# A change to a kernel

A Trainium2 kernel in Tile. Each change is traced through the code before it is run; then its result is given, and at the end why.

## The inputs

From the reference program:

~~~python
D_MODEL = 1024
BATCH = 1
SEQ = 512
DEPTH = 1
HEAD_DIM = 64
V_DIM = 2 * HEAD_DIM
N_HEADS = D_MODEL // V_DIM
D_QK = 2 * N_HEADS * HEAD_DIM
D_V = N_HEADS * V_DIM
D_CONV = D_MODEL
CONV_WIDTH = 31
D_FF = 4 * D_MODEL
N_BRANCH = 2
N_MOD = 6
ROPE_THETA = 10000.0
Q_BLOCK = 128
EPS = 1e-6
D_IN = 2 * D_CONV + 2 * D_QK + D_V + N_BRANCH * D_MODEL
kernel_name = "hybrid_conformer_diffattn_block"
_first_inputs = setup_inputs
_narrow_inputs = setup_inputs
~~~

The reference program's inputs, by name, type and shape:

~~~text
x: float32 [1, 512, 1024]
c: float32 [1, 1024]
w_ada: float32 [1, 1024, 6144]
b_ada: float32 [1, 6144]
pre_norm1: float32 [1, 1024]
post_norm1: float32 [1, 1024]
w_in: float32 [1, 1024, 7168]
conv_w: float32 [1, 31, 1024]
conv_b: float32 [1, 1024]
conv_ln_g: float32 [1, 1024]
conv_ln_b: float32 [1, 1024]
conv_w_out: float32 [1, 1024, 1024]
conv_b_out: float32 [1, 1024]
lambda_q1: float32 [1, 64]
lambda_k1: float32 [1, 64]
lambda_q2: float32 [1, 64]
lambda_k2: float32 [1, 64]
head_norm: float32 [1, 128]
w_o: float32 [1, 1024, 1024]
pre_norm2: float32 [1, 1024]
post_norm2: float32 [1, 1024]
w_ff1: float32 [1, 1024, 4096]
w_ff2: float32 [1, 4096, 1024]
~~~

## The kernel

This version passes the check below.

~~~python
from contextlib import ExitStack
import numpy as np
import concourse.bass as bass
import concourse.tile as tile
from concourse import mybir
from concourse.masks import make_causal_mask, make_identity
from concourse._compat import with_exitstack
F32 = mybir.dt.float32
F32R = mybir.dt.float32r
BF16 = mybir.dt.bfloat16
AF = mybir.ActivationFunctionType
ALU = mybir.AluOpType
AX = mybir.AxisListType
P = 128
D = 1024
T = 512
KT = D // P
NTB = T // P
NH = 8
HD = 64
CW = 31
PAD = CW - 1
UW = 544
DFF = 4 * D
EPS = 1e-6
LAM_INIT = 0.2
NEG = -1e30
CFG = {'raw': 3, 'hi': 3, 'lo': 3, 'ahead': 1, 'araw': 1, 'qk': 10, 'vb': 3, 'plane': 5, 'dma_u': 3, 'dma_g': 1, 'dma_r': 3, 'dma_c': 0, 'dma_o': 0, 'dma_f1': 0, 'dma_f2': 0, 'dma_first': 1, 'r_u': 0.7, 'r_g': 0.65, 'r_p': 0.5, 'r_c1': 0.45, 'r_c': 0.4, 'd1': 2.0, 'd2': 0.8, 'd3': 0.8, 'evac': 200, 'mod_pe': ((0, 0), (0, 1)), 'wa': 6, 'f_dve': 1, 'wn': 1, 'tail': 2, 'co_att': 7, 'nsplit': 2, 'lag': 8, 'rope_dma': 1, 'ada_dma': 0, 'r_a': 0.15, 'rb': 1, 'tail0': 0, 'sc_dve': 1, 'deep': 1, 'alb': 2, 'h2_act': 0, 'fpre': 2, 'mod_wait': 1, 'pin_mod': 0, 'pin_aT': 0, 'pin_oT': 0, 'ada_rl': 0, 'av_copy': 1, 'nfore': 2, 'kfore': 4, 'wo_at': 5}
def r32(ap):
    return ap.bitcast(F32R)
def halves(n=2):
    return [slice(i * T, (i + 1) * T) for i in range(n)]
@with_exitstack
def block_kernel(ctx, tc, io, out):
    nc = tc.nc
    w_in, w_ada = io["w_in"][0], io["w_ada"][0]
    w_co, w_o, w_ff1, w_ff2 = io["conv_w_out"][0], io["w_o"][0], io["w_ff1"][0], io["w_ff2"][0]
    x_src = io["x"][0].rearrange("(b p) d -> b p d", p=P)
    out_v = out[0].rearrange("(b p) d -> b p d", p=P)
    const = ctx.enter_context(tc.tile_pool(name="const", bufs=1))
    planes = ctx.enter_context(tc.tile_pool(name="planes", bufs=1))
    wp = ctx.enter_context(tc.tile_pool(name="wp", bufs=1))
    tmp = ctx.enter_context(tc.tile_pool(name="tmp", bufs=1))
    ps = ctx.enter_context(tc.tile_pool(name="ps", bufs=1, space=bass.MemoryType.PSUM))
    def plane(name):
        return tmp.tile([P, T], F32, tag="plane", name=name, bufs=CFG["plane"])
    def small(name, n):
        return tmp.tile([P, n], F32, tag="small", name=name, bufs=16)
    def ps_proj(name):
        return ps.tile([P, T], F32, tag="pj", name=name, bufs=2)
    def ps_wide(name):
        return ps.tile([P, 2, T], F32, tag="s", name=name, bufs=2)
    def ps_t(name):
        return ps.tile([P, T], F32, tag="t", name=name)
    def ps_o(name):
        return ps.tile([P, T], F32, tag="o", name=name)
    p0_stack = ExitStack()
    p0 = p0_stack.enter_context(tc.tile_pool(name="p0", bufs=1))
    pa = p0.tile([P, P], F32, name="pa")
    pb = p0.tile([P, P], F32, name="pb")
    pc = p0.tile([8, P], F32, name="pc")
    nc.sync.dma_start(pc, io["c"].rearrange("o (r c) -> (o r) c", c=P))
    nc.scalar.dma_start(pa[0:48], io["b_ada"].rearrange("o (r c) -> (o r) c", c=P))
    nc.scalar.dma_start(pa[48:56], io["pre_norm1"].rearrange("o (r c) -> (o r) c", c=P))
    x_sb = p0.tile([P, NTB, D], F32, name="x_sb")
    ident = const.tile([P, P], F32, name="ident")
    make_identity(nc, ident)
    cs = const.tile([P, KT], F32, name="cs")
    pt = ps_t("c_t")
    nc.tensor.transpose(pt[:, 0:8], pc, ident[0:8, 0:8])
    silu = nc.scalar.activation(cs, pt[:, 0:8], AF.Silu)
    def load_wa(k0, n):
        was = []
        for base in (D, 0):
            wa = p0.tile([P, KT, CFG["wn"] * P], F32, tag="wa", name="wa", bufs=CFG["wa"])
            c0 = base + k0 * P
            nc.sync.dma_start(wa[:, :, 0:n], w_ada[:, c0:c0 + n].rearrange("(k p) c -> p k c", p=P))
            was.append(wa)
        return was
    wa_first = load_wa(0, P)
    for tb in range(NTB):
        nc.sync.dma_start(x_sb[:, tb], x_src[tb])
    one = const.tile([P, 1], F32, name="one")
    nc.vector.memset(one, 1.0)
    onesd = const.tile([P, P], F32, name="onesd")
    nc.vector.memset(onesd, 1.0 / D)
    mhalf = const.tile([P, 4], F32, name="mhalf")
    nc.vector.memset(mhalf, -0.5)
    mone = const.tile([P, 1], F32, name="mone")
    nc.vector.memset(mone, -1.0)
    epsc = const.tile([P, 1], F32, name="epsc")
    nc.vector.memset(epsc, EPS)
    identr = const.tile([P, P], F32, name="identr")
    maskr = const.tile([P, P], F32, name="maskr")
    pac = const.tile([P, 56], F32, name="pac")
    pbc = const.tile([P, 57], F32, name="pbc")
    bada1 = const.tile([P, 48], F32, name="bada1")
    cw = const.tile([P, KT, CW], F32, name="cw")
    s1, sh1, s2, sh2, g1, g2 = (const.tile([P, KT], F32, name=n) for n in ("s1", "sh1", "s2", "sh2", "g1", "g2"))
    hnc = const.tile([P, 1], F32, name="hnc")
    neglam = const.tile([P, 1], F32, name="neglam")
    bada = pac[:, 0:48]
    pre1 = pac[:, 48:56]
    conv_b, ln_g, ln_b, b_out, pre2, post1, post2 = (pbc[:, 8 * i:8 * i + 8] for i in range(7))
    def group(slot, name, width=T):
        w = UW if slot == "U" else T
        pairs = [None] * (KT // 2)
        def at(ct, sl=slice(0, width)):
            i = ct // 2
            if pairs[i] is None:
                pairs[i] = planes.tile([P, 2, w], F32, tag=f"{slot}{i}", name=f"{name}{i}")
            return pairs[i][:, ct % 2, sl]
        def pair(i):
            at(2 * i)
            return pairs[i]
        at.pair = pair
        return at
    U, ACC, GC, GA = group("U", "u", PAD + T), group("ACC", "acc"), group("GC", "gc"), group("GA", "ga")
    HH, HL = group("HH", "hh"), group("HL", "hl")
    def rstd_of(dst, ms):
        nc.gpsimd.tensor_scalar(ms[:, 0:1], ms[:, 0:1], ms[:, 1:2] if ms.shape[1] == 2 else 0.0, EPS, ALU.add, ALU.add)
        nc.gpsimd.tensor_tensor(dst, ms[:, 0:1], mhalf[:, 0:1], ALU.pow)
    nsplit = {}
    def sub_w(hi, lo, raw, kind):
        nc.scalar.copy(r32(hi), raw)
        n = nsplit[kind] = nsplit.get(kind, 0) + 1
        every = CFG.get("dma_" + kind, 0)
        if kind == "first" and n <= CFG["f_dve"]:
            every = 0
        if every == 1 or (every > 1 and n % every):
            nc.scalar.activation(r32(lo), raw, AF.Copy, scale=-1.0)
            nc.gpsimd.dma_start(r32(lo), raw, accum_op=ALU.add)
        else:
            vec.tensor_tensor(r32(lo), raw, hi, ALU.subtract)
    def raw_tile(shape, name):
        return wp.tile(shape, F32, tag="raw", name=f"raw_{name}", bufs=CFG["raw"])
    def split_w(raw, shape, name, kind):
        hi = wp.tile(shape, F32, tag="hi", name=f"hi_{name}", bufs=CFG["hi"])
        lo = wp.tile(shape, F32, tag="lo", name=f"lo_{name}", bufs=CFG["lo"])
        sub_w(hi, lo, raw, kind)
        return hi, lo
    def w_cols(w, col, name, kind):
        raw = raw_tile([P, KT, P], name)
        nc.sync.dma_start(raw, w[:, col:col + P].rearrange("(k p) c -> p k c", p=P))
        return split_w(raw, [P, KT, P], name, kind)
    def w_v(g, kk):
        raw = raw_tile([P, 4, 2 * P], "v")
        c0 = 4 * D + 2 * g * P
        nc.sync.dma_start(raw, w_in[kk * T:(kk + 1) * T, c0:c0 + 2 * P].rearrange("(k p) c -> p k c", p=P))
        return split_w(raw, [P, 4, 2 * P], "v", "r")
    def w_rows(w, k, name, kind):
        raw = raw_tile([P, D], name)
        nc.sync.dma_start(raw, w[k * P:(k + 1) * P])
        return split_w(raw, [P, D], name, kind)
    w_specs, w_ready = [], []
    def next_w():
        while w_specs and len(w_ready) <= CFG["ahead"]:
            fn, *args = w_specs.pop(0)
            w_ready.append(fn(*args))
        return w_ready.pop(0)
    plog = []
    def mm3(o, sh, sl, mh, ml, first, last):
        nc.tensor.matmul(o, r32(sh), r32(mh), start=first, stop=False)
        nc.tensor.matmul(o, r32(sh), r32(ml), start=False, stop=False)
        plog[:] = [nc.tensor.matmul(o, r32(sl), r32(mh), start=False, stop=last)]
    vlog = []
    class Front:
        def __getattr__(self, name):
            op = getattr(nc.vector, name)
            def call(*args, **kw):
                ins = op(*args, **kw)
                vlog.append(ins.ins if hasattr(ins, "ins") else ins)
                return ins
            return call
    class Beside:
        def __getattr__(self, name):
            op = getattr(nc.vector, name)
            def call(*args, **kw):
                lag = CFG["lag"]
                if lag < 0 or len(vlog) <= lag:
                    return op(*args, **kw)
                with tc.issue_after(vlog[-1 - lag]):
                    return op(*args, **kw)
            return call
    vec, bgv = Front(), Beside()
    def ins_of(ins):
        return ins.ins if hasattr(ins, "ins") else ins
    def behind(on=True):
        return tc.issue_after(ins_of(plog[-1])) if on and plog else ExitStack()
    clk = dict(t=0.0, bg=0.0, ada=0.0, rate=0.0, resume=0.0)
    att_q, bg_q, ada_q = [], [], []
    def tick(dt):
        clk["t"] += dt
        clk["bg"] += dt * clk["rate"]
        while bg_q and clk["bg"] >= 1.0:
            clk["bg"] -= 1.0
            if next(bg_q[0], "end") == "end":
                bg_q.pop(0)
        clk["ada"] += dt * CFG["r_a"]
        while ada_q and clk["ada"] >= 1.0:
            clk["ada"] -= 1.0
            if next(ada_q[0], "end") == "end":
                ada_q.pop(0)
        while att_q and clk["t"] >= clk["resume"]:
            d = next(att_q[0], None)
            if d is None:
                att_q.pop(0)
            else:
                clk["resume"] = clk["t"] + d
    def drain_att():
        while att_q:
            if next(att_q[0], None) is None:
                att_q.pop(0)
    def drain_bg(left=0):
        while ada_q and not left:
            if next(ada_q[0], "end") == "end":
                ada_q.pop(0)
        while len(bg_q) > left:
            if next(bg_q[0], "end") == "end":
                bg_q.pop(0)
    def proj(mh, ml, o):
        hi, lo = next_w()
        for k in range(KT):
            mm3(o, hi[:, k], lo[:, k], mh(k), ml(k), k == 0, k == KT - 1)
            tick(0.65)
    nfirst = 3
    for ct in range(nfirst, KT):
        w_specs += [(w_cols, w_in, ct * P, "ua", "u"), (w_cols, w_in, D + ct * P, "ub", "u")]
    for ct in range(KT):
        w_specs.append((w_cols, w_in, 6 * D + ct * P, "gate", "g"))
    for g in range(NH // 2):
        for c0 in (2 * D, 3 * D, 2 * D + T, 3 * D + T):
            w_specs.append((w_cols, w_in, c0 + g * P, "qk", "r"))
        w_specs += [(w_v, g, 0), (w_v, g, 1)]
    conv_gates = (4, 5, 6, 7, 0, 1, 2, 3)
    for ct in conv_gates:
        w_specs.append((w_cols, w_in, 5 * D + ct * P, "gate", "g"))
    for ct in range(KT):
        w_specs.append((w_cols, w_co, ct * P, "co", "c"))
    cwr = p0.tile([CW, D], F32, name="cwr")
    lamv = p0.tile([P, 4, HD], F32, name="lamv")
    pt = ps_t("pa_t")
    nc.tensor.transpose(pt[:, 0:56], pa[0:56], ident[0:56, 0:56])
    nc.vector.tensor_copy(pac, pt[:, 0:56])
    nc.vector.tensor_scalar(bada1, bada, 1.0, None, ALU.add)
    ssx = small("ssx", NTB)
    rsx = small("rsx", NTB)
    for tb in range(NTB):
        junk = p0.tile([P, D], BF16, tag="junk", name="junk")
        with tc.issue_after(silu.ins if hasattr(silu, "ins") else silu):
            nc.scalar.activation(junk, x_sb[:, tb], AF.Square, scale=D ** -0.5, accum_out=ssx[:, tb:tb + 1])
        rstd_of(rsx[:, tb:tb + 1], ssx[:, tb:tb + 1])
        nc.vector.tensor_scalar(x_sb[:, tb], x_sb[:, tb], rsx[:, tb:tb + 1], None, ALU.mult)
    grp_s = [ps_wide("g0"), ps_wide("g1")]
    grp = [ps_proj("g2"), ps_proj("g3"), grp_s[0][:, 0], grp_s[0][:, 1], grp_s[1][:, 0], grp_s[1][:, 1]]
    def first_chunk(k):
        raw = raw_tile([P, 2, nfirst * P], "f")
        rows = w_in[k * P:(k + 1) * P]
        nc.sync.dma_start(raw[:, 0], rows[:, 0:nfirst * P])
        nc.sync.dma_start(raw[:, 1], rows[:, D:D + nfirst * P])
        return split_w(raw, [P, 2, nfirst * P], "f", "first")
    for k0, nk in (((0, 1), (1, 1), (2, 2), (4, 2), (6, 2)) if CFG["wn"] == 2 else [(k, 1) for k in range(KT)]):
        n = nk * P
        was = load_wa(k0, n) if k0 else wa_first
        firsts = [first_chunk(k0 + j) for j in range(nk)]
        on_pe = [(k0, i) in CFG["mod_pe"] for i in range(2)]
        accs = [None if on_pe[i] else p0.tile([P, CFG["wn"] * P], F32, tag="acc", name="acc", bufs=4) for i in range(2)]
        for q in range(KT):
            for wa, acc in zip(was, accs):
                if acc is None:
                    continue
                if q == 0:
                    nc.vector.tensor_scalar(acc[:, 0:n], wa[:, 0, 0:n], cs[:, 0:1], None, ALU.mult)
                else:
                    nc.vector.scalar_tensor_tensor(acc[:, 0:n], wa[:, q, 0:n], cs[:, q:q + 1], acc[:, 0:n], ALU.mult, ALU.add)
        for j in range(nk):
            k = k0 + j
            po = ps_o("mod")
            js = slice(j * P, (j + 1) * P)
            for i in range(2):
                if on_pe[i]:
                    for q in range(KT):
                        nc.tensor.matmul(po[:, i:i + 1], was[i][:, q, js], cs[:, q:q + 1], start=q == 0, stop=q == KT - 1)
                else:
                    nc.tensor.matmul(po[:, i:i + 1], accs[i][:, js], one, start=True, stop=True)
            nc.vector.scalar_tensor_tensor(s1[:, k:k + 1], po[:, 0:1], bada1[:, 8 + k:9 + k], pre1[:, k:k + 1], ALU.add, ALU.mult)
            nc.vector.tensor_scalar(sh1[:, k:k + 1], po[:, 1:2], bada[:, k:k + 1], None, ALU.add)
            pt = ps_t("xT")
            for tb in range(NTB):
                nc.tensor.transpose(pt[:, tb * P:(tb + 1) * P], x_sb[:, tb, k * P:(k + 1) * P], ident)
            h = plane("h")
            nc.scalar.activation(r32(HH(k)), pt, AF.Identity, bias=sh1[:, k:k + 1], scale=s1[:, k:k + 1])
            nc.scalar.activation(h, pt, AF.Identity, bias=sh1[:, k:k + 1], scale=s1[:, k:k + 1])
            nc.vector.tensor_tensor(r32(HL(k)), h, HH(k), ALU.subtract)
            hi, lo = firsts[j]
            for i in range(2 * nfirst):
                sl = (slice(None), i % 2, slice((i // 2) * P, (i // 2 + 1) * P))
                mm3(grp[i], hi[sl], lo[sl], HH(k), HL(k), k == 0, k == KT - 1)
    for i, n in enumerate(("conv_b", "conv_ln_g", "conv_ln_b", "conv_b_out", "pre_norm2", "post_norm1", "post_norm2")):
        nc.sync.dma_start(pb[8 * i:8 * i + 8], io[n].rearrange("o (r c) -> (o r) c", c=P))
    nc.sync.dma_start(pb[56:57], io["head_norm"])
    nc.sync.dma_start(cwr, io["conv_w"][0])
    for i, n in enumerate(("lambda_q1", "lambda_q2", "lambda_k1", "lambda_k2")):
        nc.sync.dma_start(lamv[:, i], io[n][0].partition_broadcast(P))
    maskf = p0.tile([P, P], F32, name="maskf")
    make_causal_mask(nc, maskf, NEG)
    nc.vector.tensor_copy(r32(maskr), maskf)
    nc.vector.tensor_copy(r32(identr), ident)
    pt = ps_t("pb_t")
    nc.tensor.transpose(pt[:, 0:57], pb[0:57], ident[0:57, 0:57])
    nc.vector.tensor_copy(pbc, pt[:, 0:57])
    nc.vector.tensor_scalar(hnc, pbc[:, 56:57], (1.0 - LAM_INIT) * float(P) ** 0.5, None, ALU.mult)
    po = ps_o("cw_t")
    for ct in range(KT):
        nc.tensor.transpose(po[:, ct * CW:(ct + 1) * CW], cwr[:, ct * P:(ct + 1) * P], ident[0:CW, 0:CW])
    nc.vector.tensor_copy(cw, po[:, 0:KT * CW].rearrange("p (k c) -> p k c", c=CW))
    for i in range(KT // 2):
        nc.gpsimd.memset(U.pair(i)[:, :, 0:PAD], 0.0)
    lprod = p0.tile([P, 2, HD], F32, name="lprod")
    lsum = small("lsum", 2)
    nc.vector.tensor_tensor(lprod, lamv[:, 0:2], lamv[:, 2:4], ALU.mult)
    nc.vector.tensor_reduce(lsum, lprod, AX.X, ALU.add)
    lexp = small("lexp", 2)
    nc.scalar.activation(lexp, lsum, AF.Exp)
    nc.vector.tensor_tensor(neglam, lexp[:, 1:2], lexp[:, 0:1], ALU.subtract)
    nc.vector.tensor_scalar(neglam, neglam, -LAM_INIT, None, ALU.add)
    p0_stack.close()
    att_stack = ExitStack()
    ap_ = att_stack.enter_context(tc.tile_pool(name="att", bufs=1))
    cosT = ap_.tile([P, T], F32, name="cosT")
    sinT = ap_.tile([P, T], F32, name="sinT")
    nc.sync.dma_start(cosT, io["cos"])
    nc.sync.dma_start(sinT, io["sin"])
    u_done = [False] * KT
    def conv_steps():
        for c0 in range(0, KT, 2):
            for j in range(CW):
                for ct in (c0, c0 + 1):
                    while not u_done[ct]:
                        yield
                    src = U(ct, slice(j, j + T))
                    wcol = cw[:, ct, j:j + 1]
                    if j == 0:
                        nc.scalar.activation(ACC(ct), src, AF.Identity, bias=conv_b[:, ct:ct + 1], scale=wcol)
                    else:
                        bgv.scalar_tensor_tensor(ACC(ct), src, wcol, ACC(ct), ALU.mult, ALU.add)
                yield
    CH, CL = group("U", "ch"), group("ACC", "cl")
    def conv_norm():
        tot = plane("tot")
        bgv.tensor_tensor(tot, ACC(0), ACC(1), ALU.add)
        for ct in range(2, KT):
            bgv.tensor_tensor(tot, tot, ACC(ct), ALU.add)
            if ct % 2:
                yield
        mean = ap_.tile([P, T], F32, tag="rl", name="mean")
        pm = ps_t("mean")
        nc.tensor.matmul(pm, onesd, tot, start=True, stop=True)
        nc.scalar.copy(mean, pm)
        yield
        sqs = plane("sqs")
        for ct in range(KT):
            bgv.tensor_tensor(ACC(ct), ACC(ct), mean, ALU.subtract)
            if ct == 0:
                nc.scalar.activation(sqs, ACC(ct), AF.Square)
            else:
                sq = plane("sq")
                nc.scalar.activation(sq, ACC(ct), AF.Square)
                bgv.tensor_tensor(sqs, sqs, sq, ALU.add)
            yield
        pv = ps_t("var")
        nc.tensor.matmul(pv, onesd, sqs, start=True, stop=True)
        rl = ap_.tile([P, T], F32, tag="rl", name="rl")
        nc.scalar.activation(rl, pv, AF.Sqrt, bias=epsc)
        for i in range(4):
            bgv.reciprocal(rl[:, i * P:(i + 1) * P], rl[:, i * P:(i + 1) * P])
        yield
        for c0 in range(0, KT, 2):
            zs = [plane("z"), plane("z")]
            for ct, z in zip((c0, c0 + 1), zs):
                bgv.tensor_tensor(z, ACC(ct), rl, ALU.mult)
                nc.scalar.activation(z, z, AF.Silu, bias=ln_b[:, ct:ct + 1], scale=ln_g[:, ct:ct + 1])
            for ct, z in zip((c0, c0 + 1), zs):
                nc.scalar.copy(r32(CH(ct)), z)
                bgv.tensor_tensor(r32(CL(ct)), z, CH(ct), ALU.subtract)
            yield
    def ada_cols(base, half, dst):
        col = base * D + half * T
        if CFG["ada_dma"]:
            acc = wp.tile([P, T], F32, tag="ada", name="ada")
            for q in range(KT):
                raw = acc if q == 0 else wp.tile([P, T], F32, tag="araw", name="raw_a", bufs=CFG["araw"])
                nc.sync.dma_start(raw, w_ada[q * P:(q + 1) * P, col:col + T])
                nc.scalar.activation(raw, raw, AF.Copy, scale=cs[:, q:q + 1])
                if q:
                    nc.gpsimd.dma_start(acc, raw, accum_op=ALU.add)
                yield
        else:
            acc = plane("ada") if base == 5 or not CFG["ada_rl"] else ap_.tile([P, T], F32, tag="rl", name="ada")
            for q in range(0, KT, 2):
                raw = wp.tile([P, 2, T], F32, tag="araw", name="raw_a", bufs=CFG["araw"])
                nc.sync.dma_start(raw, w_ada[q * P:(q + 2) * P, col:col + T].rearrange("(k p) c -> p k c", p=P))
                for i in range(2):
                    if q + i == 0:
                        bgv.tensor_scalar(acc, raw[:, 0], cs[:, 0:1], None, ALU.mult)
                    else:
                        bgv.scalar_tensor_tensor(acc, raw[:, i], cs[:, q + i:q + i + 1], acc, ALU.mult, ALU.add)
                yield
        for _ in range(CFG["mod_wait"]):
            yield
        with behind(CFG["pin_mod"]):
            po = ps_t("modc")
            for i in range(4):
                nc.tensor.transpose(po[:, i * P:(i + 1) * P], acc[:, i * P:(i + 1) * P], ident)
        sl = slice(half * 4, half * 4 + 4)
        b = bada[:, base * 8 + half * 4:base * 8 + half * 4 + 4]
        bgv.tensor_reduce(dst[:, sl], po.rearrange("p (k c) -> p k c", c=P), AX.X, ALU.add)
        bgv.tensor_tensor(dst[:, sl], dst[:, sl], b, ALU.add)
    def modulations():
        for base, dst in ((4, s2), (3, sh2), (2, g1)):
            for half in range(2):
                yield from ada_cols(base, half, dst)
        bgv.scalar_tensor_tensor(s2, s2, 1.0, pre2, ALU.add, ALU.mult)
        bgv.tensor_tensor(g1, g1, post1, ALU.mult)
    def gate_mod():
        for half in range(2):
            yield from ada_cols(5, half, g2)
        bgv.tensor_tensor(g2, g2, post2, ALU.mult)
    def gate_rows(cols, slot):
        rows = post.tile([P, 2, T], F32, tag=slot, name=f"rows_{slot}")
        for half in range(2):
            dg = plane("diag")
            for i in range(4):
                ct = half * 4 + i
                vec.tensor_scalar(dg[:, i * P:(i + 1) * P], ident, cols[:, ct:ct + 1], float(D), ALU.mult, ALU.mult)
            po = ps_t("rows")
            nc.tensor.matmul(po, onesd, dg, start=True, stop=True)
            nc.scalar.copy(rows[:, half], po)
        return rows
    bg_q += [conv_steps(), conv_norm()]
    ada_q.append(modulations())
    def glu(ct, pa_, pb_):
        sg = plane("sg")
        with tc.high_priority(offset=CFG["evac"]):
            nc.scalar.activation(sg, pb_, AF.Sigmoid)
            vec.tensor_tensor(U(ct, slice(PAD, PAD + T)), pa_, sg, ALU.mult)
        u_done[ct] = True
    for ct in range(nfirst):
        glu(ct, grp[2 * ct], grp[2 * ct + 1])
    clk["rate"] = CFG["r_u"]
    for ct in range(nfirst, KT):
        o = ps_wide("uab")
        proj(HH, HL, o[:, 0])
        proj(HH, HL, o[:, 1])
        glu(ct, o[:, 0], o[:, 1])
    def gate(dst, ct):
        o = ps_proj("gate")
        proj(HH, HL, o)
        with tc.high_priority(offset=CFG["evac"]):
            nc.scalar.activation(dst(ct), o, AF.Sigmoid)
    def rope_a(is_q, name):
        o = ps_proj(name)
        proj(HH, HL, o)
        f, sw = plane("qf"), plane("qs")
        with tc.high_priority(offset=CFG["evac"]):
            evac = nc.scalar.activation(f, o, AF.Copy, scale=HD ** -0.5 if is_q else 1.0)
        vec.tensor_tensor(sw, f, sinT, ALU.mult)
        vec.tensor_tensor(f, f, cosT, ALU.mult)
        for b in range(4):
            s = (b ^ 1) * 32
            nc.gpsimd.dma_start(f[b * 32:(b + 1) * 32], sw[s:s + 32], accum_op=ALU.add)
        return is_q, name, f, evac
    def rope_b(g, part, after):
        is_q, name, f, _ = part
        def qk(n):
            return ap_.tile([P, T], F32, tag="qk", name=f"{name}_{n}", bufs=CFG["qk"])
        A, B = slice(0, HD), slice(HD, P)
        hi, lo = plane(f"{name}hi"), plane(f"{name}lo")
        with tc.issue_after(after) if CFG["rb"] else ExitStack():
            nc.scalar.copy(r32(hi), f)
        vec.tensor_tensor(r32(lo), f, hi, ALU.subtract)
        t0, t1 = qk("t0"), qk("t1")
        if is_q:
            for t, half in ((t0, A), (t1, B)):
                nc.scalar.dma_start(t[A], hi[half])
            for t, half in ((t0, A), (t1, B)):
                nc.sync.dma_start(t[B], lo[half])
            return t0, t1
        i = 2 * (1 - g % 2) + int(name[1]) - 1
        kl = planes.tile([P, 2, T], F32, tag=f"GC{i}", name=f"kl{i}")
        for t, half in ((t0, A), (t1, B)):
            for rows in (A, B):
                nc.scalar.dma_start(t[rows], hi[half])
        for j, half in enumerate((A, B)):
            for rows in (A, B):
                nc.sync.dma_start(kl[rows, j], lo[half])
        return t0, t1, kl
    def v_tiles(g, between):
        hl = [next_w(), next_w()]
        vts = [ap_.tile([P, NTB, 2 * P], F32, tag="v", name="vt", bufs=CFG["vb"]) for j in range(2)]
        for b0 in (0, 2):
            o = ps_proj("v")
            for i in range(2):
                sl = slice((b0 + i) * P, (b0 + i + 1) * P)
                for k in range(KT):
                    hi, lo = hl[k // 4]
                    mm3(o[:, i * 2 * P:(i + 1) * 2 * P], HH(k, sl), HL(k, sl), hi[:, k % 4], lo[:, k % 4], k == 0, k == KT - 1)
                    tick(0.33)
            ov = o.rearrange("p (b j c) -> p b j c", j=2, c=P)
            for j in range(2):
                vh, vl = vts[j][:, b0:b0 + 2, 0:P], vts[j][:, b0:b0 + 2, P:]
                with tc.high_priority(offset=CFG["evac"]):
                    evac = nc.scalar.copy(r32(vh), ov[:, :, j])
                    vec.tensor_tensor(r32(vl), ov[:, :, j], vh, ALU.subtract)
            if b0 == 0:
                last = between(ins_of(evac))
        return vts, last
    tails = []
    def heads(g, q, kk, vts):
        units = [(j, qb) for j in range(2) for qb in range(NTB)]
        probs, acc = {}, {}
        def scores(j, qb):
            n = (qb + 1) * P
            qs = slice(qb * P, n)
            if qb == 0:
                acc[j] = [small("l", 2 * NTB), None]
            lsm = acc[j][0]
            s = ps_wide("s")
            for b in range(2):
                qt, kt, kl = q[b][j], kk[b][j], kk[b][2]
                o = s[:, b, 0:n]
                nc.tensor.matmul(o, r32(qt[:, qs]), r32(kt[:, 0:n]), start=True, stop=False)
                nc.tensor.matmul(o, r32(qt[:, qs]), r32(kl[:, j, 0:n]), start=False, stop=False)
                nc.tensor.matmul(s[:, b, qs], r32(identr), r32(maskr), start=False, stop=True)
            nm = small("nm", 2)
            vec.tensor_reduce(nm, s[:, :, 0:n], AX.X, ALU.max, negate=True)
            p = [ap_.tile([P, T], F32, tag=f"p{b}", name=f"p{b}", bufs=2 - b) for b in range(2)]
            for b in (1, 0):
                nc.scalar.activation(p[b][:, 0:n], s[:, b, 0:n], AF.Exp, bias=nm[:, b:b + 1],
                                     accum_out=lsm[:, b * NTB + qb:b * NTB + qb + 1])
            f, r1 = small("f", 1), small("r1", 1)
            nc.gpsimd.tensor_tensor(r1, lsm[:, NTB + qb:NTB + qb + 1], mone, ALU.pow)
            vec.scalar_tensor_tensor(f, lsm[:, qb:qb + 1], neglam, r1, ALU.mult, ALU.mult)
            vec.scalar_tensor_tensor(p[0][:, 0:n], p[1][:, 0:n], f, p[0][:, 0:n], ALU.mult, ALU.add)
            probs[j, qb] = p[0]
        def turn(j, qb):
            n = (qb + 1) * P
            a = probs[j, qb]
            pt = ps_t("aT")
            with behind(CFG["pin_aT"]):
                for kb in range(qb + 1):
                    ks = slice(kb * P, (kb + 1) * P)
                    nc.tensor.transpose(pt[:, ks], a[:, ks], ident)
            ah = ap_.tile([P, T], F32, tag="ah", name="ah", bufs=2)
            al = ap_.tile([P, T], F32, tag="al", name="al", bufs=CFG["alb"])
            nc.scalar.copy(r32(ah[:, 0:n]), pt[:, 0:n])
            vec.tensor_tensor(r32(al[:, 0:n]), pt[:, 0:n], ah[:, 0:n], ALU.subtract)
            probs[j, qb] = ah, al
        def weigh(j, qb):
            if qb == 0:
                acc[j][1] = ps_o("av")
            po = acc[j][1]
            ah, al = probs.pop((j, qb))
            v = vts[j]
            o = po[:, qb % 2 * 2 * P:(qb % 2 + 1) * 2 * P]
            for kb in range(qb + 1):
                ks = slice(kb * P, (kb + 1) * P)
                nc.tensor.matmul(o, r32(ah[:, ks]), r32(v[:, kb]), start=kb == 0, stop=False)
            for kb in range(qb + 1):
                ks = slice(kb * P, (kb + 1) * P)
                nc.tensor.matmul(o[:, 0:P], r32(al[:, ks]), r32(v[:, kb, 0:P]), start=False, stop=kb == qb)
        def out_part(j, qb):
            po = acc[j][1]
            if qb == 0:
                acc[j] += [ap_.tile([P, T], F32, tag="on", name="on", bufs=2), small("ss", NTB)]
            on, ss = acc[j][2:]
            if qb % 2 == 0:
                return
            o2 = on[:, (qb - 1) * P:(qb + 1) * P].rearrange("p (b c) -> p b c", c=P)
            p2 = po.rearrange("p (b h c) -> p b h c", b=2, c=P)
            nc.scalar.copy(o2, p2[:, :, 1])
            vec.tensor_tensor(o2, p2[:, :, 0], o2, ALU.add)
            for b in (qb - 1, qb):
                junk = ap_.tile([P, P], BF16, tag="junk", name="junk3")
                nc.scalar.activation(junk, on[:, b * P:(b + 1) * P], AF.Square, accum_out=ss[:, b:b + 1])
        def norm(j):
            lsm, po, on, ss = acc[j]
            l2 = small("l2", NTB)
            vec.tensor_tensor(l2, lsm[:, 0:NTB], lsm[:, 0:NTB], ALU.mult)
            vec.scalar_tensor_tensor(l2, l2, P * EPS, ss, ALU.mult, ALU.add)
            rs = small("rs", NTB)
            nc.gpsimd.tensor_tensor(rs, l2, mhalf, ALU.pow)
            tails.append((2 * g + j, on, rs))
        def scale_out():
            h, on, rs = tails[0]
            v = on.rearrange("p (b c) -> p b c", c=P)
            vec.tensor_tensor(v, v, rs.unsqueeze(2).broadcast_to([P, NTB, P]), ALU.mult)
        def turn_back():
            h, on, rs = tails.pop(0)
            pt = ps_t("oT")
            with behind(CFG["pin_oT"]):
                for qb in range(NTB):
                    qs = slice(qb * P, (qb + 1) * P)
                    nc.tensor.transpose(pt[:, qs], on[:, qs], ident)
            vec.scalar_tensor_tensor(GA(h), pt, hnc, GA(h), ALU.mult, ALU.mult)
        nu, deep = len(units), CFG["deep"]
        scores(*units[0])
        yield CFG["d2"]
        for i in range(nu + deep):
            if i + 1 < nu:
                scores(*units[i + 1])
                yield CFG["d1"]
            if i < nu:
                turn(*units[i])
                yield CFG["d2"]
            if i < deep:
                continue
            u = units[i - deep]
            weigh(*u)
            out_part(*u)
            if u[1] == NTB - 1:
                norm(u[0])
            elif tails and u[1] == min(CFG["tail0"], CFG["tail"]):
                scale_out()
            if tails and u[1] == CFG["tail"]:
                turn_back()
            yield CFG["d3"]
        if g == NH // 2 - 1:
            scale_out()
            yield CFG["d1"]
            turn_back()
    clk["rate"] = CFG["r_g"]
    for ct in range(KT):
        gate(GA, ct)
    for g in range(NH // 2):
        clk["rate"] = CFG["r_p"]
        qk, part = [], None
        for is_q, name in ((True, "q1"), (False, "k1"), (True, "q2"), (False, "k2")):
            nxt = rope_a(is_q, name)
            if part:
                qk.append(rope_b(g, part, ins_of(nxt[3])))
            part = nxt
        vts, k2 = v_tiles(g, lambda after: rope_b(g, part, after))
        q1, k1, q2 = qk
        drain_att()
        att_q.append(heads(g, (q1, q2), (k1, k2), vts))
    clk["rate"] = CFG["r_c1"]
    for ct in conv_gates:
        gate(GC, ct)
    drain_bg()
    clk["rate"] = CFG["r_c"]
    YH, YL = group("GC", "yh"), group("GA", "yl")
    post = None
    WOH, WOL = [], []
    def load_wo():
        k = len(WOH)
        pool, th, tl = (planes, f"HH{k}", f"HL{k}") if k < 4 else (post, f"a{k - 4}", f"b{k - 4}")
        WOH.append(pool.tile([P, D], F32, tag=th, name="woh"))
        WOL.append(pool.tile([P, D], F32, tag=tl, name="wol"))
        raw = raw_tile([P, D], "wo")
        nc.sync.dma_start(raw, w_o[k * P:(k + 1) * P])
        sub_w(WOH[k], WOL[k], raw, "o")
    def merge(i):
        ys = []
        for ct in (2 * i, 2 * i + 1):
            ys.append(plane("y"))
            vec.tensor_tensor(ys[-1], GC(ct), GA(ct), ALU.add)
        for ct, y in zip((2 * i, 2 * i + 1), ys):
            nc.scalar.copy(r32(YH(ct)), y)
            vec.tensor_tensor(r32(YL(ct)), y, YH(ct), ALU.subtract)
    def end_attention():
        drain_att()
        drain_bg()
        att_stack.close()
        return ctx.enter_context(tc.tile_pool(name="post", bufs=1))
    for ct in range(KT):
        if ct == CFG["co_att"]:
            post = end_attention()
        o = ps_proj("yc")
        proj(CH, CL, o)
        with tc.high_priority(offset=CFG["evac"]):
            vec.scalar_tensor_tensor(GC(ct), o, b_out[:, ct:ct + 1], GC(ct), ALU.add, ALU.mult)
        if ct % 2 and ct < KT - 1:
            merge(ct // 2)
        if CFG["wo_at"] <= ct < CFG["wo_at"] + 4:
            load_wo()
    if post is None:
        post = end_attention()
    merge(KT // 2 - 1)
    while len(WOH) < KT:
        load_wo()
    x2 = [post.tile([P, 2, T], F32, tag=f"x{tb}", name=f"x2{tb}") for tb in range(NTB)]
    def X(i):
        return x2[i // 2][:, i % 2]
    for tb in range(NTB):
        nc.sync.dma_start(x2[tb].rearrange("p h c -> p (h c)"), x_src[tb])
    G1 = gate_rows(g1, "g1r")
    for c in range(DFF // P):
        w_specs.append((w_cols, w_ff1, c * P, "ff1", "f1"))
    nkf = DFF // P
    nend = 8
    for c in range(nkf - nend):
        w_specs.append((w_rows, w_ff2, c, "ff2", "f2"))
    def residual(tb, hv, gr):
        ss = small("ss2", 2)
        ts = []
        for i in range(2):
            junk = plane("junk2")
            nc.scalar.activation(junk, hv[i], AF.Square, scale=D ** -0.5, accum_out=ss[:, i:i + 1])
            t = plane("t")
            vec.tensor_tensor(t, hv[i], gr[:, i], ALU.mult)
            ts.append(t)
        rs = small("rs2", 1)
        rstd_of(rs, ss)
        for i in range(2):
            xs = X(2 * tb + i)
            vec.scalar_tensor_tensor(xs, ts[i], rs, xs, ALU.mult, ALU.add)
    H2H, H2L = group("U", "h2h"), group("ACC", "h2l")
    def second_norm(tb):
        ss = small("ss3", 2)
        for i in range(2):
            junk = plane("junk3")
            nc.scalar.activation(junk, X(2 * tb + i), AF.Square, scale=D ** -0.5, accum_out=ss[:, i:i + 1])
        rs = small("rs3", 1)
        rstd_of(rs, ss)
        tsl = slice(tb * P, (tb + 1) * P)
        for i in range(2):
            xn = plane("xn")
            vec.tensor_scalar(xn, X(2 * tb + i), rs, None, ALU.mult)
            pt = ps_t("x2T") if i == 0 else ps_o("x2T")
            h = plane("h2")
            for q in range(4):
                qs = slice(q * P, (q + 1) * P)
                nc.tensor.transpose(pt[:, qs], xn[:, qs], ident)
            for q in range(4):
                ct = 4 * i + q
                qs = slice(q * P, (q + 1) * P)
                if i == CFG["h2_act"]:
                    nc.scalar.activation(h[:, qs], pt[:, qs], AF.Identity, bias=sh2[:, ct:ct + 1], scale=s2[:, ct:ct + 1])
                else:
                    vec.tensor_scalar(h[:, qs], pt[:, qs], s2[:, ct:ct + 1], sh2[:, ct:ct + 1], ALU.mult, ALU.add)
            for q in range(2):
                pi = 2 * i + q
                src = h[:, 2 * q * P:2 * (q + 1) * P].rearrange("p (q c) -> p q c", c=P)
                nc.scalar.copy(r32(H2H.pair(pi)[:, :, tsl]), src)
                vec.tensor_tensor(r32(H2L.pair(pi)[:, :, tsl]), src, H2H.pair(pi)[:, :, tsl], ALU.subtract)
    def y_part(o, tb, k0, k1):
        tsl = slice(tb * P, (tb + 1) * P)
        for half, hs in enumerate(halves()):
            for k in range(k0, k1):
                mm3(o[:, half], YH(k, tsl), YL(k, tsl), WOH[k][:, hs], WOL[k][:, hs], k == 0, k == KT - 1)
    nfore = CFG["nfore"]
    os_ = [ps_wide("y") for _ in range(nfore)]
    for tb in range(nfore):
        y_part(os_[tb], tb, 0, CFG["kfore"])
    for tb in range(NTB):
        if tb < nfore:
            o = os_[tb]
            y_part(o, tb, CFG["kfore"], KT)
        else:
            o = ps_wide("y")
            y_part(o, tb, 0, KT)
        residual(tb, (o[:, 0], o[:, 1]), G1)
        second_norm(tb)
    F0, F1 = group("HH", "f0"), group("HL", "f1")
    F2 = [None] * KT
    def fplane(c):
        if c < 16:
            return F0(c) if c < 8 else F1(c - 8)
        i = (c - 16) // 2
        if F2[i] is None:
            F2[i] = post.tile([P, 2, T], F32, tag=f"{'ab'[i // 4]}{i % 4}", name="f2")
        return F2[i][:, c % 2]
    def f_split(c, fh, fl):
        nc.scalar.copy(r32(fh), fplane(c))
        vec.tensor_tensor(r32(fl), fplane(c), fh, ALU.subtract)
    f_ready = []
    def f_next(c):
        fh, fl = plane("fh"), plane("fl")
        f_split(c, fh, fl)
        f_ready.append((fh, fl))
        return f_ready
    (ada_q if CFG["ada_dma"] else bg_q).append(gate_mod())
    clk["rate"] = 0.2
    for c in range(DFF // P):
        o = ps_proj("ff1")
        hi, lo = next_w()
        spans = ((0, 3 * P), (3 * P, T)) if c < CFG["nsplit"] else ((0, T),)
        for a, b in spans:
            for k in range(KT):
                mm3(o[:, a:b], hi[:, k], lo[:, k], H2H(k, slice(a, b)), H2L(k, slice(a, b)), k == 0, k == KT - 1)
                if c > 3:
                    tick(0.65)
        r = plane("r")
        nc.scalar.activation(r, o, AF.Relu)
        nc.scalar.activation(fplane(c), r, AF.Square)
        if c == DFF // P - 3:
            drain_bg()
            G2 = gate_rows(g2, "g1r")
            for c0 in range(CFG["fpre"]):
                f_next(c0)
    sa, sb = ps_wide("f0"), ps_wide("f1")
    fo = [(sa[:, 0], sa[:, 1]), (sb[:, 0], sb[:, 1]), (ps_t("f4"), ps_o("f5")), (ps_proj("f6"), ps_proj("f7"))]
    for c in range(nkf - nend):
        hi, lo = next_w()
        fh, fl = f_ready.pop(0) if f_ready else f_next(c).pop(0)
        for tb in range(NTB):
            tsl = slice(tb * P, (tb + 1) * P)
            for half, hs in enumerate(halves()):
                mm3(fo[tb][half], fh[:, tsl], fl[:, tsl], hi[:, hs], lo[:, hs], c == 0, False)
    LA, LB = group("ACC", "la"), group("U", "lb")
    FH, FL = group("HH", "fh"), group("HL", "fl")
    W2H = [planes.tile([P, D], F32, tag=f"{'GC' if i < 4 else 'GA'}{i % 4}", name="w2h") for i in range(nend)]
    def lo_plane(i, half):
        q = 2 * (i % 4) + half
        return LA(q) if i < 4 else LB(q)
    for i in range(nend):
        c = nkf - nend + i
        raw = raw_tile([P, D], "w2")
        nc.sync.dma_start(raw, w_ff2[c * P:(c + 1) * P])
        nc.scalar.copy(r32(W2H[i]), raw)
        for half, hs in enumerate(halves()):
            vec.tensor_tensor(r32(lo_plane(i, half)), raw[:, hs], W2H[i][:, hs], ALU.subtract)
        f_split(c, FH(i), FL(i))
    for tb in range(NTB):
        tsl = slice(tb * P, (tb + 1) * P)
        for half, hs in enumerate(halves()):
            for i in range(nend):
                mm3(fo[tb][half], FH(i, tsl), FL(i, tsl), W2H[i][:, hs], lo_plane(i, half), False, i == nend - 1)
        residual(tb, fo[tb], G2)
        for half, hs in enumerate(halves()):
            nc.sync.dma_start(out_v[tb][:, hs], X(2 * tb + half))
_INS = ["x", "c", "w_ada", "b_ada", "pre_norm1", "post_norm1", "w_in", "conv_w", "conv_b", "conv_ln_g",
        "conv_ln_b", "conv_w_out", "conv_b_out", "lambda_q1", "lambda_k1", "lambda_q2", "lambda_k2",
        "head_norm", "w_o", "pre_norm2", "post_norm2", "w_ff1", "w_ff2"]
def rope_tables():
    half = HD // 2
    inv = np.float32(10000.0) ** (-np.arange(0, HD, 2, dtype=np.float32) / np.float32(HD))
    ang = inv[:, None] * np.arange(T, dtype=np.float32)[None, :]
    cos, sin = np.cos(ang), np.sin(ang)
    return np.concatenate([cos] * 4), np.concatenate([sin, -sin] * 2)
def build(arrays):
    import concourse.bacc as _bacc
    nc = _bacc.Bacc("TRN2", target_bir_lowering=False, num_devices=1)
    io = {}
    for n, a in arrays.items():
        io[n.removeprefix("in_").removesuffix("_dram")] = nc.dram_tensor(
            n, a.shape, mybir.dt.from_np(a.dtype), kind="ExternalInput").ap()
    out = nc.dram_tensor("out_0_dram", (1, T, D), F32, kind="ExternalOutput").ap()
    with tile.TileContext(nc) as tc:
        block_kernel(tc, io, out)
    return nc
def kernel(**inputs):
    from concourse.bass_utils import run_bass_kernel_spmd as _run
    arrays = {f"in_{n}_dram": np.ascontiguousarray(np.asarray(inputs[n])) for n in _INS}
    arrays["in_cos_dram"], arrays["in_sin_dram"] = rope_tables()
    nc = build(arrays)
    r = _run(nc, [arrays], core_ids=[0])
    return r.results[0]["out_0_dram"]
~~~

## The check

Each version is built for the chip and then run in the instruction-level simulator with its race detector on. The run must end, and the outputs must be finite and agree with the reference within bounds. A version can fail by a data race, a semaphore race, a deadlock, NaN or inf, wrong values, a read of memory that it has not written, or a refusal by the build. The simulator fills memory that was never written with NaN and refuses most reads of bytes that still belong to an earlier tile. Tile gives a tile its slot at its first write; tiles of one tag take their slots in the order in which the code first writes them, while other ready work may be reordered; a deadlock over slots is found when the kernel is built.

## Change 1, to the kernel above

~~~diff
--- before.py
+++ after.py
@@ -25,7 +25,7 @@
 EPS = 1e-6
 LAM_INIT = 0.2
 NEG = -1e30
-CFG = {'raw': 3, 'hi': 3, 'lo': 3, 'ahead': 1, 'araw': 1, 'qk': 10, 'vb': 3, 'plane': 5, 'dma_u': 3, 'dma_g': 1, 'dma_r': 3, 'dma_c': 0, 'dma_o': 0, 'dma_f1': 0, 'dma_f2': 0, 'dma_first': 1, 'r_u': 0.7, 'r_g': 0.65, 'r_p': 0.5, 'r_c1': 0.45, 'r_c': 0.4, 'd1': 2.0, 'd2': 0.8, 'd3': 0.8, 'evac': 200, 'mod_pe': ((0, 0), (0, 1)), 'wa': 6, 'f_dve': 1, 'wn': 1, 'tail': 2, 'co_att': 7, 'nsplit': 2, 'lag': 8, 'rope_dma': 1, 'ada_dma': 0, 'r_a': 0.15, 'rb': 1, 'tail0': 0, 'sc_dve': 1, 'deep': 1, 'alb': 2, 'h2_act': 0, 'fpre': 2, 'mod_wait': 1, 'pin_mod': 0, 'pin_aT': 0, 'pin_oT': 0, 'ada_rl': 0, 'av_copy': 1, 'nfore': 2, 'kfore': 4, 'wo_at': 5}
+CFG = {'raw': 3, 'hi': 3, 'lo': 3, 'ahead': 1, 'araw': 1, 'qk': 10, 'vb': 3, 'plane': 5, 'dma_u': 3, 'dma_g': 1, 'dma_r': 3, 'dma_c': 0, 'dma_o': 0, 'dma_f1': 0, 'dma_f2': 0, 'dma_first': 1, 'r_u': 0.7, 'r_g': 0.65, 'r_p0': 0.7, 'r_p': 0.5, 'r_c': 0.4, 'd1': 2, 'd2': 0.6, 'd3': 0.6, 'evac': 200, 'mod_pe': ((0, 0), (0, 1)), 'wa': 6, 'f_dve': 1, 'wn': 1, 'tail': 2, 'co_att': 7, 'nsplit': 2, 'lag': 8, 'rope_dma': 1, 'ada_dma': 0, 'r_a': 0.15, 'rb': 1, 'tail0': 0, 'sc_dve': 1, 'deep': 1, 'alb': 2, 'h2_act': 0, 'fpre': 2, 'mod_wait': 1, 'pin_mod': 0, 'pin_aT': 0, 'pin_oT': 0, 'ada_rl': 0, 'av_copy': 1, 'nfore': 2, 'kfore': 4, 'wo_at': 5}
 def r32(ap):
     return ap.bitcast(F32R)
 def halves(n=2):
@@ -86,8 +86,6 @@
     nc.vector.memset(onesd, 1.0 / D)
     mhalf = const.tile([P, 4], F32, name="mhalf")
     nc.vector.memset(mhalf, -0.5)
-    mone = const.tile([P, 1], F32, name="mone")
-    nc.vector.memset(mone, -1.0)
     epsc = const.tile([P, 1], F32, name="epsc")
     nc.vector.memset(epsc, EPS)
     identr = const.tile([P, P], F32, name="identr")
@@ -227,14 +225,11 @@
     for ct in range(nfirst, KT):
         w_specs += [(w_cols, w_in, ct * P, "ua", "u"), (w_cols, w_in, D + ct * P, "ub", "u")]
     for ct in range(KT):
-        w_specs.append((w_cols, w_in, 6 * D + ct * P, "gate", "g"))
+        w_specs += [(w_cols, w_in, 5 * D + ct * P, "gate", "g"), (w_cols, w_in, 6 * D + ct * P, "gate", "g")]
     for g in range(NH // 2):
         for c0 in (2 * D, 3 * D, 2 * D + T, 3 * D + T):
             w_specs.append((w_cols, w_in, c0 + g * P, "qk", "r"))
         w_specs += [(w_v, g, 0), (w_v, g, 1)]
-    conv_gates = (4, 5, 6, 7, 0, 1, 2, 3)
-    for ct in conv_gates:
-        w_specs.append((w_cols, w_in, 5 * D + ct * P, "gate", "g"))
     for ct in range(KT):
         w_specs.append((w_cols, w_co, ct * P, "co", "c"))
     cwr = p0.tile([CW, D], F32, name="cwr")
@@ -332,6 +327,7 @@
     nc.sync.dma_start(cosT, io["cos"])
     nc.sync.dma_start(sinT, io["sin"])
     u_done = [False] * KT
+    conv_at = [0, 0]
     def conv_steps():
         for c0 in range(0, KT, 2):
             for j in range(CW):
@@ -344,6 +340,7 @@
                         nc.scalar.activation(ACC(ct), src, AF.Identity, bias=conv_b[:, ct:ct + 1], scale=wcol)
                     else:
                         bgv.scalar_tensor_tensor(ACC(ct), src, wcol, ACC(ct), ALU.mult, ALU.add)
+                conv_at[:] = [c0 // 2, j]
                 yield
     CH, CL = group("U", "ch"), group("ACC", "cl")
     def conv_norm():
@@ -438,7 +435,7 @@
             nc.scalar.copy(rows[:, half], po)
         return rows
     bg_q += [conv_steps(), conv_norm()]
-    ada_q.append(modulations())
+    (ada_q if CFG["ada_dma"] else bg_q).append(modulations())
     def glu(ct, pa_, pb_):
         sg = plane("sg")
         with tc.high_priority(offset=CFG["evac"]):
@@ -453,11 +450,13 @@
         proj(HH, HL, o[:, 0])
         proj(HH, HL, o[:, 1])
         glu(ct, o[:, 0], o[:, 1])
-    def gate(dst, ct):
-        o = ps_proj("gate")
-        proj(HH, HL, o)
-        with tc.high_priority(offset=CFG["evac"]):
-            nc.scalar.activation(dst(ct), o, AF.Sigmoid)
+    clk["rate"] = CFG["r_g"]
+    for ct in range(KT):
+        for dst in (GC, GA):
+            o = ps_proj("gate")
+            proj(HH, HL, o)
+            with tc.high_priority(offset=CFG["evac"]):
+                nc.scalar.activation(dst(ct), o, AF.Sigmoid)
     def rope_a(is_q, name):
         o = ps_proj(name)
         proj(HH, HL, o)
@@ -482,18 +481,19 @@
         t0, t1 = qk("t0"), qk("t1")
         if is_q:
             for t, half in ((t0, A), (t1, B)):
-                nc.scalar.dma_start(t[A], hi[half])
+                nc.sync.dma_start(t[A], hi[half])
             for t, half in ((t0, A), (t1, B)):
                 nc.sync.dma_start(t[B], lo[half])
             return t0, t1
-        i = 2 * (1 - g % 2) + int(name[1]) - 1
-        kl = planes.tile([P, 2, T], F32, tag=f"GC{i}", name=f"kl{i}")
+        b = int(name[1]) - 1
+        print("conv at", g, name, conv_at)
+        kl = planes.tile([P, 2, UW], F32, tag=f"U{b}", name=f"kl{b}")
         for t, half in ((t0, A), (t1, B)):
             for rows in (A, B):
-                nc.scalar.dma_start(t[rows], hi[half])
+                nc.sync.dma_start(t[rows], hi[half])
         for j, half in enumerate((A, B)):
             for rows in (A, B):
-                nc.sync.dma_start(kl[rows, j], lo[half])
+                nc.sync.dma_start(kl[rows, j, 0:T], lo[half])
         return t0, t1, kl
     def v_tiles(g, between):
         hl = [next_w(), next_w()]
@@ -538,9 +538,9 @@
             for b in (1, 0):
                 nc.scalar.activation(p[b][:, 0:n], s[:, b, 0:n], AF.Exp, bias=nm[:, b:b + 1],
                                      accum_out=lsm[:, b * NTB + qb:b * NTB + qb + 1])
-            f, r1 = small("f", 1), small("r1", 1)
-            nc.gpsimd.tensor_tensor(r1, lsm[:, NTB + qb:NTB + qb + 1], mone, ALU.pow)
-            vec.scalar_tensor_tensor(f, lsm[:, qb:qb + 1], neglam, r1, ALU.mult, ALU.mult)
+            f = small("f", 1)
+            vec.reciprocal(f, lsm[:, NTB + qb:NTB + qb + 1])
+            vec.scalar_tensor_tensor(f, lsm[:, qb:qb + 1], neglam, f, ALU.mult, ALU.mult)
             vec.scalar_tensor_tensor(p[0][:, 0:n], p[1][:, 0:n], f, p[0][:, 0:n], ALU.mult, ALU.add)
             probs[j, qb] = p[0]
         def turn(j, qb):
@@ -629,11 +629,8 @@
             scale_out()
             yield CFG["d1"]
             turn_back()
-    clk["rate"] = CFG["r_g"]
-    for ct in range(KT):
-        gate(GA, ct)
     for g in range(NH // 2):
-        clk["rate"] = CFG["r_p"]
+        clk["rate"] = CFG["r_p"] if g else CFG["r_p0"]
         qk, part = [], None
         for is_q, name in ((True, "q1"), (False, "k1"), (True, "q2"), (False, "k2")):
             nxt = rope_a(is_q, name)
@@ -644,10 +641,7 @@
         q1, k1, q2 = qk
         drain_att()
         att_q.append(heads(g, (q1, q2), (k1, k2), vts))
-    clk["rate"] = CFG["r_c1"]
-    for ct in conv_gates:
-        gate(GC, ct)
-    drain_bg()
+    drain_bg(1)
     clk["rate"] = CFG["r_c"]
     YH, YL = group("GC", "yh"), group("GA", "yl")
     post = None
~~~

### Trace

1. The diff in order.
 - CFG: drops `r_c1`, adds `r_p0` 0.7, sets d2 and d3 to 0.6.
 - `mone` is removed.
 - `w_specs`: GC and GA gate columns are interleaved before the qk/v weights; the late `conv_gates` specs go.
 - `conv_at` and a `print`: Python only.
 - `modulations()` moves from `ada_q` to `bg_q`, third after `conv_steps()` and `conv_norm()`.
 - Gates: GC and GA are both computed before attention, tag `pj`.
 - `rope_b`: q and k DMAs go to `nc.sync`; `kl` moves from tags GC0..GC3 to U0/U1, shape [P, 2, UW], columns 0:T used.
 - `scores`: `r1` goes and `vec.reciprocal` writes `f`.
 - Group loop: rate is `r_p0` for g = 0; the late gate loop goes; `drain_bg(1)` replaces `drain_bg()`.

2. Names and weights. `mone` was read only in the removed `pow` line and `r_c1` only in the removed rate line. `w_specs` order is u, (5D, 6D) pairs, then per group qk×4 and v×2, then co. The calls of `next_w()` follow that: `for dst in (GC, GA)` takes 5D into GC and 6D into GA. The weights match.

3. `vec.reciprocal(f, lsm[:, NTB + qb:...])` reads the `accum_out` of the b = 1 Exp and writes an SBUF [P,1]; the next op reads `f` as a pointer scalar and input. The Trainium skill's VectorE page warns that a same-engine read of a [P,1] result needs a semaphore; these are Tile accesses on named tiles, and Tile tracks RAW dependencies. Legal and ordered.

4. GC tags. GC is now written before attention, and `kl` no longer occupies GC. `YH` takes the tags after the `GC` reads in `merge`. Nothing else claims them in between, so this closes.

5. `drain_bg(1)` leaves at most one generator, `modulations()`; `conv_norm` is exhausted before `proj(CH, CL, o)`. `end_attention` calls `drain_bg()`, so s2, sh2 and g1 are finished before `G1 = gate_rows(g1, "g1r")`. Closed.

6. Shape and bytes for `kl`: [P, 2, 544] equals U's pair; 0:512 is written in both planes and both partition halves, and scores read `kl[:, j, 0:n]`, n ≤ 512. Every byte read has a writer.

7. Tags U0/U1 have three tenants: U, `kl`, and `CH = group("U", "ch")`. Does a conv read of U(0..3) follow the first `kl`? Count `bg_q` steps. U projections: 10 × 8 × 0.65 = 52, times 0.7 = 36.4. Gates: 16 × 5.2 = 83.2, times 0.65 = 54.08. Sum 90.48 at the start of g = 0. `conv_steps` yields 31 per pair: pair 0 is steps 1–31, pair 1 is 32–62, pair 2 is 63–93, pair 3 is 94–124. No `u_done` stall occurs: u(3) is ready at clock 10.4 and pair 1 begins near 45.7; u(7) is ready at 52, before step 94.

8. In g = 0 each `rope_a` adds 3.64: q1 94.12, k1 97.76, q2 101.40; then `rope_b` of k1 takes U0. k2 reaches 105.04 and half of v adds 3.70 (108.74), where k2 takes U1. U0 and U1 had their last conv reads by step 62. That side is safe.

9. Where do the CH tiles come in code order? Call 125 ends `conv_steps` and costs a credit. `conv_norm` then yields at ct = 3, 5, 7 (126–128), after the mean (129), eight times for the squares (130–137), after the variance (138), then once per CH pair: CH pair 0 at step 139, pair 1 at 140, pair 2 at 141, pair 3 at 142.

10. Later groups. g = 0 ends at 112.43. g = 1 at rate 0.5: `rope_a` adds 2.6 and v adds 5.28: q2 120.23 (kl U0), k2 122.83, half v 125.47 (kl U1), end 128.11. Both precede step 139. g = 2: q1 130.71, k1 133.31, q2 135.91: `kl` takes U0 before CH. k2 138.51; after the first half of v, 141.15. So steps 139, 140 and 141 are already emitted when `between(ins_of(evac))` calls `rope_b` for k2 of g = 2. Its `kl1` on U1 is first written in code after CH pair 1 on U1. In g = 3 both `kl` tiles come after CH as well.

11. Can `kl1` of g = 2 get its slot? Pool `planes` has `bufs=1`, so it must wait for CH pair 1 to be released. CH pair 1 is read by `proj(CH, CL, o)` for every one of the eight output columns, all emitted after the group loop. First writes within one tag keep code order, so `kl1` cannot go ahead of CH.

12. Does the proj depend on `kl1`, or can it be reordered ahead? `scores` of g = 2 reads `kk[1][2]` for every unit, so no unit of g = 2 completes, and its `v` tiles stay held. Tag "v" has `'vb': 3`: g = 2 holds two, g = 3's first `vt` takes the third, and its second must wait for g = 2's `vts[0]`, released only after `weigh` of g = 2.
 The g = 3 PSUM tiles `ps_proj("v")` (b0 = 0 and 2) are evacuated into both `vts`, so both `pj` slots (bufs=2) stay held. `ps_proj("yc")` comes later in tag `pj` and finds no slot. Thus: yc waits for v evacuation, which waits for g = 2 heads, which wait for `kl1`, which waits for CH, which waits for yc's matmuls. The cycle is closed.

13. Does some other order escape? The `qk` ring of 10 tightens it: g = 2 holds eight, leaving two for q1 of g = 3. All links are slot waits or data dependencies, and none depends on timing. The counts have margin: step 140 is needed and 141.15 is reached.

14. Remaining place: the q and k copies on `nc.sync` only change queue; their destinations are separate tiles tracked by Tile. No race is found there.

15. Weighing: operands, weights and the reciprocal close. The reuse of U0/U1 for `kl` interleaves with CH from g = 2 on, and a slot cycle follows on every schedule. The forecast is a deadlock, expected to be found when the kernel is built.

Verdict before the run: it deadlocks (chance of passing: 4 in 100).

### Result

The version deadlocked.

~~~text
DeadlockException: Deadlock detected!
Tile ch0_3272 (needed by I-3273, InstTensorCopy from kernel.py::381) is waiting for a slot of tag 'U0' of pool 'planes' (bufs=1); all of that tag's slots are held by kl0_3106.
Tile s_3596 (needed by I-3597, InstMatmult from kernel.py::532) is waiting for a slot of tag 's' (without tag= or offset=, a tile's tag is its name) of pool 'ps' (bufs=2); all of that tag's slots are held by s_3530, s_3550.
Tile kl1_3389 (needed by I-3394, InstDMACopy from kernel.py::496) is waiting for a slot of tag 'U1' of pool 'planes' (bufs=1); all of that tag's slots are held by ch1_3335.
Tile qs_3617 (needed by I-3619, InstTensorTensor from kernel.py::169) is waiting for a slot of tag 'plane' of pool 'tmp' (bufs=5); all of that tag's slots are held by ada_3524, k2lo_3384, qf_3616, z_3266, z_3267.
Tile raw_a_3638 (needed by I-3639, InstDMACopy from kernel.py::399) is waiting for a slot of tag 'araw' of pool 'wp' (bufs=1); all of that tag's slots are held by raw_a_3592.
Tile k2_3842 (needed by I-3850, InstMatmult from kernel.py::161) is waiting for a slot of tag 'pj' of pool 'ps' (bufs=2); all of that tag's slots are held by k1_3625, q2_3709.
Tile hi_co_3976 (needed by I-3978, InstTensorCopy from kernel.py::123) is waiting for a slot of tag 'hi' of pool 'wp' (bufs=3); all of that tag's slots are held by hi_qk_3712, hi_v_3845, hi_v_3970.
Tile raw_co_4390 (needed by I-4391, InstDMACopy from kernel.py::142) is waiting for a slot of tag 'raw' of pool 'wp' (bufs=3); all of that tag's slots are held by raw_co_3974, raw_co_4216, raw_co_4314.
If the tiles on a line above must be live at the same time, raise bufs= for their tag or give some of them another tag.
  line 851, in kernel: nc = build(arrays)
  line 844, in build: with tile.TileContext(nc) as tc:
~~~

## Trying a fix

Steps 10 and 11 name it: kl1_3389 waits for U1, held by ch1_3335, which the later yc projections read; ch0_3272 likewise waits behind kl0_3106 on U0. A repair must emit CH after every kl and after all scores that read kl.

~~~diff
--- before.py
+++ after.py
@@ -329,4 +329,5 @@
     u_done = [False] * KT
     conv_at = [0, 0]
+    kl_done = [False]
     def conv_steps():
         for c0 in range(0, KT, 2):
@@ -373,4 +374,6 @@
             bgv.reciprocal(rl[:, i * P:(i + 1) * P], rl[:, i * P:(i + 1) * P])
         yield
+        while not kl_done[0]:
+            yield
         for c0 in range(0, KT, 2):
             zs = [plane("z"), plane("z")]
@@ -642,4 +645,6 @@
         drain_att()
         att_q.append(heads(g, (q1, q2), (k1, k2), vts))
+    drain_att()
+    kl_done[0] = True
     drain_bg(1)
     clk["rate"] = CFG["r_c"]
~~~

CH and CL now follow the last kl and all its score reads in code, so U0 and U1 pass from U through four kl tenants to CH. No tile is added. The z planes and modulations also come after attention. The remaining risk is the single slot per kl tag: kl0 of the next group is requested before the previous group's last scores are emitted, but those scores need no plane or later kl. A pass is likely. Chance of passing: 87 in 100.

The patched version passed the check.

The run confirms, in the simulator and not on a chip, that the patch cures the slot cycle; no hunk ran alone. The cause's "A repair must emit CH after every kl" is too wide: only CH pairs 0 and 1 share tags with `kl`, and the scores need not come first in code, since a tile can wait for readers emitted after it, as the next group's `kl0` does. `drain_att()` gives up interleaving the g = 3 heads with the yc projections and emits more before CH than its scores. Another place to mend is CH's tag.

## Why change 1 failed

The deciding rule is the check's: a slot is taken at first write, and in code order within a tag. On a tag with one slot each tenant therefore waits for every reader of the one before it. Before the change, `kl` lay on the GC tags, which the gates wrote only after the group loop, so no `kl` shared a tag with the CH tiles that the background generator emits.

On a chip. The build stops while the instructions are being ordered, so no program exists and nothing reaches a chip.

The trace in hindsight. Steps 10 and 11 decided it, and the message confirms the U1 wait.

Step 12 is false in its detail: "both `pj` slots (bufs=2) stay held" by the `v` tiles. The message shows `pj` held by `k1_3625` and `q2_3709`, with `k2_3842` waiting, and no line for tag `v`. The chain through `vb` is not the reported one. No step states that `ch0` waits on `kl0`, the wait that closes the cycle without `v`: each g = 2 unit's scores put matmuls on `kl0` and on `kl1` into one `s` tile, both slots of tag `s` are held (`s_3530`, `s_3550`), so the later scores that would free `kl0` wait too (`s_3596`), `kl1` waits for `ch1`, and the yc projections that would free `ch1` also read `ch0`.

Step 7's "three tenants" is short: `H2H` and `LB` also take the U tags, but only later, so the cycle is unchanged. Step 3 is wrong that the next op reads `f` as a pointer scalar: there the pointer scalar is `neglam` and `f` is a tensor input; the op after it reads `f` as a pointer scalar.

The result bears out step 13: the scheduler found no order that escapes. The failing run does not test the reciprocal, queue and weight-order steps, but the patched version keeps those lines and passed.

To carry over. When a tile moves onto a single-slot tag that a background generator also uses, count the generator's calls against each first write. Two single-slot tags interleaved in opposite order, with readers that need both tiles, form a cycle.
